# A change to a kernel

A Trainium2 kernel in Tile. Each change is traced through the code before it is run; then its result is given, and at the end why.

## The inputs

From the reference program:

~~~python
D_MODEL = 1024
BATCH = 1
SEQ = 256
DEPTH = 2
PLE_DIM = 256
N_HEADS = 16
HEAD_DIM = 64
ATT_DIM = N_HEADS * HEAD_DIM
NSA_KV_HEADS = 4
NSA_KV_DIM = NSA_KV_HEADS * HEAD_DIM
CMP_BLOCK = 32
CMP_STRIDE = 16
CMP_HIDDEN = 256
SEL_BLOCK = 64
SEL_TOPN = 16
WINDOW = 512
NSA_Q_BLOCK = 64
NSA_PROJ = ATT_DIM + 6 * NSA_KV_DIM + 3 * N_HEADS
MOBA_KV_HEADS = 4
MOBA_KV_DIM = MOBA_KV_HEADS * HEAD_DIM
MOBA_BLOCK = 256
MOBA_TOPK = 3
MOBA_Q_BLOCK = 16
N_GROUPS = 4
EXPERTS_PER_GROUP = 8
N_EXPERTS = N_GROUPS * EXPERTS_PER_GROUP
TOPK_IN_GROUP = 2
D_EXPERT = 128
NORM_EPS = 1e-6
FORCED_SCORE = 1e9
DEPTH_2 = 4
N_MIXERS = 3
N_SUB = 3
D_FF = 2816
MACARON_W = 0.5
N_A = (DEPTH_2 + 2) // 3
N_B = (DEPTH_2 + 1) // 3
N_C = DEPTH_2 // 3
N_A_VRES = max(N_A - 1, 0)
RW_HEAD = 64
RW_HEADS = D_MODEL // RW_HEAD
RW_DECAY_LORA = max(32, int(round(1.8 * D_MODEL ** 0.5 / 32)) * 32)
RW_AAA_LORA = max(32, int(round(1.8 * D_MODEL ** 0.5 / 32)) * 32)
RW_GN_EPS = 64e-5
MB_GROUPS = 8
def setup_inputs(seed=0):
    out = dict(first_inputs(seed))
    for name, value in second_inputs(seed + 1).items():
        if name != "x":
            out[name + "_2"] = value
    return out
def setup_inputs(seed=0):
    import zlib
    import numpy as np
    out = dict(_drawn_inputs(seed))
    spreads = {}
    factors = {'a_ck_pos': 3.877,
     'k_norm_shared': 2.956,
     'b_q_norm': 2.739,
     'moe_b_expert': 2.916,
     'rw_w1_2': 8.0,
     'rw_w2_2': 8.0,
     'rw_a0_2': 8.0,
     'rw_k_k_2': 4.356,
     'rw_k_a_2': 4.149,
     'rw_ln_w_2': 7.653,
     'rw_ln_b_2': 8.0,
     'rw_v0_2': 8.0,
     'rw_v1_2': 3.424,
     'rw_v2_2': 3.397,
     'mb_conv_b_2': 8.0,
     'mb_D_2': 5.038,
     'mb_norm_g_2': 5.744,
     'sw_q_norm_2': 8.0,
     'sw_k_norm_2': 8.0,
     'sw_sinks_2': 200.0}
    for name, (base, spread) in spreads.items():
        noise = np.random.default_rng([zlib.crc32(name.encode()), seed]).standard_normal(out[name].shape)
        drawn = base * np.exp(spread * noise) if base else spread * noise
        out[name] = jnp.asarray(drawn.astype(out[name].dtype))
    for name, factor in factors.items():
        out[name] = (out[name] * factor).astype(out[name].dtype)
    return out
~~~

## The kernel

This version passes the check below. Parts that the changes do not touch are left out, as marked.

~~~python
import numpy as np
from contextlib import ExitStack
import concourse.bass as bass
import concourse.bacc as bacc
import concourse.tile as tile
from concourse import mybir
from concourse.bass_utils import run_bass_kernel_spmd
FT = mybir.dt.float32
I32 = mybir.dt.int32
FR = mybir.dt.float32r
AF = mybir.ActivationFunctionType
OP = mybir.AluOpType
AX = mybir.AxisListType
PSUM = bass.MemoryType.PSUM
DRAM = bass.MemoryType.DRAM
D, S, FF = 1024, 256, 2816
# ... lines 17 to 63 left out
VC, NV = vec_layout()
# ... lines 65 to 69 left out
    two = lambda v: np.concatenate([v, v]).reshape(128, 1)
# ... lines 71 to 105 left out
def _consts():
# ... lines 107 to 112 left out
    hs = np.zeros((128, 30), np.float32)
# ... lines 114 to 129 left out
CC, NCST = {}, 0
# ... lines 131 to 133 left out
def _alibi():
# ... lines 135 to 142 left out
    cb = np.full((2, 128, 16, 32), -1e30, np.float32)
# ... lines 144 to 149 left out
def prepare(x):
    x = {k: np.asarray(v) for k, v in x.items()}
    A = {}
# ... lines 153 to 164 left out
    for c in ("k", "v"):
        A[f"c{c}1"] = np.ascontiguousarray(x[f"a_c{c}_w1"][0].reshape(2, 8, 128, 256).transpose(0, 2, 1, 3)).reshape(2, 128, 2048)
        w2 = x[f"a_c{c}_w2"][0]
        if c == "k":
            w2 = np.concatenate([w2, w2], 1)
# ... lines 170 to 181 left out
    A["adaw"] = np.ascontiguousarray(x["ada_w_2"].reshape(4, D, 36, 2, 128).transpose(0, 2, 4, 3, 1)).reshape(4, 36, 128, 2048)
# ... lines 183 to 188 left out
    for j in range(2):
        A[f"l1a{j}"] = _tiles(l1[j][:, :128], 128)[0]
        A[f"l1b{j}"] = _tiles(l1[j][:, 128:], l1[j].shape[1] - 128)[0]
        w2 = [_pad_rows(x["rw_w2_2"][j], 0, 128), _pad_rows(x["rw_a2_2"][j], 64, 128),
              x["rw_g2_2"][j, :128], _pad_rows(x["rw_g2_2"][j, 128:], 0, 128)]
        if j:
            w2.append(_pad_rows(x["rw_v2_2"][0], 32, 128))
        A[f"l2{j}"] = np.ascontiguousarray(np.stack(w2))
# ... lines 197 to 210 left out
class Kern:
    def __init__(self, tc, A, out, ctx, nd=44, ns=10):
        self.tc, self.nc, self.A, self.out = tc, tc.nc, A, out
# ... lines 214 to 222 left out
        self.pt = ep(name="pt", bufs=2, space=PSUM)
# ... lines 224 to 237 left out
        cc = lambda n: self.cst[:, CC[n][0]:CC[n][0] + CC[n][1]]
        self.cc = cc
        self.ident, self.ones = cc("ident"), cc("ones")
# ... lines 241 to 244 left out
        self.gap, self.nready = 0, 2
# ... lines 246 to 251 left out
        self.eps, self.junk = (self.cp.tile([128, 1], FT, name=n) for n in ("eps", "junk"))
        nc.vector.memset(self.eps, EPS)
# ... lines 254 to 257 left out
        self.bg, self.ready, self.rate, self.arate, self.acc, self.since, self.ahead, self.spare = [], [], 0.0, 0.0, 0.0, 0, False, True
        self.mod, self.after, self.nx = {}, [], []
        self.nst, self.begin = 8, False
    def v(self, name, k=0, n=1):
        return self.vec[:, VC[name] + k:VC[name] + k + n]
    def hsel(self, t):
        return self.cc("hsel")[:, 14 - 2 * t:30 - 2 * t]
    def d(self, name, dt=FT):
        return self.dp.tile([128, 516], dt, name=name, tag="d")[:, :512]
    def t2(self, name, dt=FT):
        return self.tp.tile([128, 512], dt, name=name, tag="t2")
# ... lines 269 to 272 left out
    def ps(self, name="ps"):
        return self.pp.tile([128, 512], FT, name=name, tag="ps")
    def ptile(self, name="pt"):
        return self.pt.tile([128, 512], FT, name=name, tag="pt")
    def otile(self, name="po"):
        return self.po.tile([128, 512], FT, name=name, tag="po")
    def mm(self, out, lhsT, rhs, start=True, stop=True):
        self.nc.tensor.matmul(out, lhsT, rhs, start=start, stop=stop)
    def raw(self, ap, n):
        r = self.buffer()
        self.nc.sync.dma_start(r[:, :n], ap)
        return r
    def buffer(self, first=False):
        if first:
            return self.rawp.tile([128, 2048], FT, name="raw", tag="raw")
        self.turn += 1
        if self.ahead and self.turn % 2:
            return self.big("raw")
        return self.rawp.tile([128, 2048], FT, name="raw", tag="raw")
    def wtile(self, ap, n, k):
        r = self.raw(ap, n) if ap is not None else self.first
        H = self.hp.tile([128, 2048], FR, name="wH", tag="wH")
        L = self.hp.tile([128, 2048], FR, name="wL", tag="wL")
        cuts = lambda c: [(a, min(n, a + c)) for a in range(0, n, c)]
        parts = lambda c: cuts((k + c - 1) // c * (n // k))
# ... lines 298 to 304 stand in the diff
        if self.skip:
            self.skip -= 1
            return
        self.acc += self.rate if rate is None else rate
        while self.acc >= 1:
# ... lines 310 to 316 stand in the diff
        while self.ready:
            self.ada_run()
    def mm3(self, out, W, c0, c1, X, start=True, stop=True):
        H, L = W
        K = H.shape[1]
        for k in range(K):
            XH, XL = X[k]
            self.mm(out, H[:, k, c0:c1], XH, start and k == 0, False)
            self.mm(out, H[:, k, c0:c1], XL, False, False)
        for k in range(K):
            self.mm(out, L[:, k, c0:c1], X[k][0], False, stop and k == K - 1)
    def mm3s(self, outs, W, X):
        H, L = W
        K = H.shape[1]
        for out, c0, c1 in outs:
            for k in range(K):
                self.mm(out, H[:, k, c0:c1], X[k][0], k == 0, False)
                self.mm(out, H[:, k, c0:c1], X[k][1], False, False)
        for out, c0, c1 in outs:
            for k in range(K):
                self.mm(out, L[:, k, c0:c1], X[k][0], False, k == K - 1)
    def mm3w(self, out, W, c0, c1, X, start=True, stop=True):
        H, L = W
        K = H.shape[1]
        for k in range(K):
            self.mm(out, H[:, k, c0:c1], X[k], start and k == 0, False)
        for k in range(K):
            self.mm(out[:, :256], L[:, k, c0:c1], X[k][:, :256], False, stop and k == K - 1)
    def mm3t(self, out, W, c0, c1, X, qt):
        H, L = W
        K = H.shape[1]
        q = slice(qt * 128, qt * 128 + 128)
        for k in range(K):
            XH, XL = X[k]
            self.mm(out, XH[:, q], H[:, k, c0:c1], k == 0, False)
            self.mm(out, XL[:, q], H[:, k, c0:c1], False, False)
        for k in range(K):
            self.mm(out, X[k][0][:, q], L[:, k, c0:c1], False, k == K - 1)
    def fr_list(self, name, n):
        out = []
        for a in range(0, n, 2):
            h, l = self.d(name + "H", FR), self.d(name + "L", FR)
            for b in range(min(2, n - a)):
                out.append((h[:, b * 256:b * 256 + 256], l[:, b * 256:b * 256 + 256]))
        return out
    def split(self, dst, src):
        self.nc.scalar.activation(dst[0], src, AF.Copy)
        self.nc.vector.tensor_tensor(dst[1], src, dst[0], OP.subtract)
    def stat(self, k):
# ... lines 366 to 370 left out
        if self.nst == 1:
            nc.scalar.activation(self.ssum, self.X[:, k], AF.Square)
            self.tail = [self.ssum]
        else:
            sq = self.t2("sq")[:, :256]
            nc.scalar.activation(sq, self.X[:, k], AF.Square)
            if self.nst <= self.npool:
                nc.gpsimd.tensor_tensor(self.ssum, self.ssum, sq, OP.add)
            else:
                self.tail.append(sq)
        if self.nst == self.npre_sqrt:
            nc.scalar.activation(self.junk, self.ssum[:, 0:1], AF.Sqrt)
        if self.nst == 8:
            st = self.st = self.pss.tile([128, 512], FT, name="st", tag="st")
            self.mm(st[:, 0:2], self.zero[:, 0:1].to_broadcast([128, 128]), self.zero[:, 0:2], True, False)
            for n, t in enumerate(self.tail):
                for q in range(2):
                    self.mm(st[:, q:q + 1], t[:, q * 128:q * 128 + 128], self.ones[:, 0:1], False, n == len(self.tail) - 1 and q == 1)
    def rstd(self):
        r = self.s("r", 2)
        self.nc.scalar.activation(r, self.st[:, 0:2], AF.Sqrt, bias=self.eps, scale=1.0 / D)
        self.nc.vector.reciprocal(r, r)
        return r
    def rstd_b(self, both=False):
        r = self.rstd()
        p = self.ps("rb")
        for q in range(2):
            self.mm(p[:, q * 128:q * 128 + 128], r[:, q:q + 1].to_broadcast([128, 128]), self.ident)
# ... lines 399 to 401 left out
    def setup(self):
        self.nx = self.after.pop(0)() if self.after else []
        self.XN = [[] for _ in self.nx]
        self.xt = [None for _ in self.nx]
    def scaled(self, k):
        nc = self.nc
        for n, (g, b) in enumerate(self.nx):
# ... lines 409 to 411 left out
            if k % 2 == 0:
                self.xt[n] = [self.dp.tile([128, 516], FR, name=m, tag="d") for m in ("xnH", "xnL")]
                if b is not None:
                    h, l = (t.rearrange("p (c x) -> p c x", c=2)[:, :, 256:] for t in self.xt[n])
                    sh = b(k, 2).unsqueeze(2).to_broadcast([128, 2, 2])
                    nc.gpsimd.tensor_copy(h, sh)
                    nc.gpsimd.tensor_tensor(l, sh, h, OP.subtract)
# ... lines 419 to 422 left out
            else:
                nc.scalar.activation(h[:, :256], self.X[:, k], AF.Copy, scale=g(k))
            nc.vector.scalar_tensor_tensor(l[:, :256], self.X[:, k], g(k), h[:, :256], op0=OP.mult, op1=OP.subtract)
            self.XN[n].append((h, l))
    def routed(self, k, g):
        nc = self.nc
        if k == 0:
            self.wr = self.d("wr")
            nc.scalar.dma_start(self.wr[:, :288], self.A["rout"][self.imoe])
            self.rt, self.XT, self.U = self.ptile("rt"), [], []
        if k % 2 == 0:
            self.U.append(self.d("u"))
# ... lines 435 to 474 left out
    def resid(self, k, src, gate=None):
# ... lines 476 to 483 left out
    def q_proj(self, ap, X, rb=None, half=None):
# ... lines 485 to 504 left out
        W = self.wtile(ap[0], 2048, 8)
        for w in range(4):
# ... lines 507 to 511 left out
            if w < 3:
                W = self.wtile(ap[w + 1], 2048, 8)
            if w == 2:
                apply(0, r)
            sq = self.t2("qsq")
# ... lines 517 to 526 left out
    def load_sel(self, n):
        out = []
        for i in range(n):
            a = self.d("sel")
            self.nc.scalar.dma_start(a[:32], self.A["sel"][i])
            out.append(a)
        return lambda t: out[t // 4][:32, (t % 4) * 128:(t % 4) * 128 + 128]
    def gain(self, kname, qname):
        g = self.s("gn", 1)
        self.nc.vector.scalar_tensor_tensor(g, self.v(kname), 0.125, self.v(qname), op0=OP.mult, op1=OP.mult)
        return g
    def k_proj(self, ap, X, g, rs=None):
        nc = self.nc
        W = self.wtile(ap, 2048, 8)
# ... lines 541 to 543 left out
        sq = self.t2("ksq")
        if rs is None:
            nc.scalar.activation(sq, p, AF.Square)
        else:
            for q in range(2):
                nc.scalar.activation(sq[:, q * 256:q * 256 + 256], p[:, q * 256:q * 256 + 256], AF.Square, scale=rs[:, q:q + 1])
        r = self.s("kr", 8)
        nc.vector.tensor_reduce(r, sq.rearrange("p (a b) -> p a b", b=64), AX.X, OP.add)
        nc.scalar.activation(r, r, AF.Sqrt, bias=self.eps, scale=1.0 / 64)
        nc.vector.reciprocal(r, r)
        if rs is not None:
            nc.vector.tensor_tensor(r.rearrange("p (q h) -> p q h", q=2), r.rearrange("p (q h) -> p q h", q=2),
                                    rs.unsqueeze(2).to_broadcast([128, 2, 4]), OP.mult)
        k = self.t2("k")
        nc.vector.tensor_tensor(k.rearrange("p (a b) -> p a b", b=64), p.rearrange("p (a b) -> p a b", b=64),
                                r.unsqueeze(2).to_broadcast([128, 8, 64]), OP.mult)
        def finish():
            pt = self.ptile()
            for pr in range(2):
                for q in range(2):
                    nc.tensor.transpose(pt[:, pr * 256 + q * 128:pr * 256 + q * 128 + 128],
                                        k[:, q * 256 + pr * 128:q * 256 + pr * 128 + 128], self.ident)
            out = []
            for pr in range(2):
                kp = self.d("KP")
                nc.gpsimd.memset(kp, 0.0)
                for h in range(2):
                    rows = slice(h * 64, h * 64 + 64)
                    nc.vector.tensor_scalar(kp[rows, h * 256:h * 256 + 256], pt[rows, pr * 256:pr * 256 + 256],
                                            g[rows], None, op0=OP.mult)
                out.append(kp.rearrange("p (h k) -> p h k", h=2))
            return out
        return finish
    def v_proj(self, ap, X, rs=None):
        W = self.wtile(ap, 2048, 8)
# ... lines 579 to 582 left out
        for q in range(2):
            self.nc.scalar.activation(v[:, q * 256:q * 256 + 256], p[:, q * 256:q * 256 + 256], AF.Copy, scale=1.0 if rs is None else rs[:, q:q + 1])
        return v.rearrange("p (q c) -> p q c", q=2)
    def pipe(self, units):
        live = []
        for u in units:
            live.append(u)
            live = [g for g in live if next(g, self) is not self]
            self.tick(self.arate)
        while live:
            live = [g for g in live if next(g, self) is not self]
    def attend(self, Q, branches, bias, sink=False, first=None):
# ... lines 595 to 597 left out
        def unit(t, q, bi):
            K, V, gate = branches[bi]
            pr = t // 4
            nk = 128 * (q + 1)
            p = self.ps("s").rearrange("p (h k) -> p h k", h=2)
            self.mm(p[:, :, :nk], Q[t][:, q * 128:q * 128 + 128], K[pr][:, :, :nk])
            yield
            sb = self.d("sb").rearrange("p (h k) -> p h k", h=2)
            m = self.s("m", 8)
            for h in range(2):
                b = bias(t, h)[:, 256 - nk:256]
# ... lines 609 to 613 left out
            if sink:
                nc.vector.tensor_tensor(m[:, 6:8], sk, m[:, 0:2], OP.subtract)
            yield
            for h in range(2):
                nc.scalar.activation(sb[:, h, :nk], sb[:, h, :nk], AF.Exp, bias=m[:, 2 + h:3 + h], accum_out=m[:, 4 + h:5 + h])
            if sink:
                nc.scalar.activation(m[:, 6:8], m[:, 6:8], AF.Exp)
            yield
# ... lines 622 to 625 left out
            nc.vector.reciprocal(m[:, 4:6], m[:, 4:6])
# ... lines 627 to 630 left out
            pt = self.ptile()
            for h in range(2):
                for kt in range(q + 1):
                    nc.tensor.transpose(pt[:, (h * (q + 1) + kt) * 128:(h * (q + 1) + kt) * 128 + 128],
                                        sb[:, h, kt * 128:kt * 128 + 128], self.ident)
            yield
            P = self.d("PT")
            n = 2 * (q + 1) * 128
            nc.scalar.activation(P[:, :n], pt[:, :n], AF.Copy)
            if bi == 0:
                acc[t, q] = self.otile()[:, :128]
                if first is not None:
                    first(acc[t, q], t, q)
            po = acc[t, q]
            for h in range(2):
                g = 2 * pr + h
                for kt in range(q + 1):
                    self.mm(po[h * 64:h * 64 + 64], V[:, kt, g * 64:g * 64 + 64],
                            P[:, (h * (q + 1) + kt) * 128:(h * (q + 1) + kt) * 128 + 128],
                            first is None and bi == 0 and kt == 0, bi == len(branches) - 1 and kt == q)
# ... lines 651 to 656 stand in the diff
        out = []
        for i in range(8):
            a = self.d("al")
            self.nc.sync.dma_start(a, self.A["alibi"][i])
            out.append(a)
        return lambda t, h: out[t][:, h * 256:h * 256 + 256]
    def narrow(self, ap, n, X):
        W = self.wtile(ap, 8 * n, 8)
# ... lines 665 to 744 stand in the diff
        src = []
        for w in range(2):
            W = self.wtile(A["nsa_kv"][w] if w else None, 2048, 8)
            p = self.ps()
            for m in range(2):
                self.mm3(p[:, m * 256:m * 256 + 256], W, m * 128, m * 128 + 128, X)
            if w == 0:
                self.first_stat()
                rs, rb = self.rstd_b(True)
                nc.vector.tensor_copy(self.identR, self.ident)
                nc.vector.tensor_copy(self.sumR, self.cc("sum4"))
            b = self.d("cT")
# ... lines 757 to 775 stand in the diff
        pt = self.ptile()
        for q in range(2):
            nc.tensor.transpose(pt[:, q * 64:q * 64 + 48], sg[:48, q * 128:q * 128 + 128], self.ident[:48, :48])
# ... lines 779 to 785 stand in the diff
            b = self.d("cb")
            nc.scalar.dma_start(b, A["cmpb"][q])
            cb.append(b)
        PC = {}
        def compressed(h):
            for q in range(2):
                p = self.ps("sc")[:, :256]
                for t in range(4):
                    self.mm(p[:, t * 64:t * 64 + 64], Q[4 * h + t][:, q * 128:q * 128 + 128], KC[:, h * 64:h * 64 + 64])
                sc = self.t2("sc")[:, :256]
                v3 = sc.rearrange("p (s n) -> p s n", s=8)
                nc.vector.tensor_tensor(sc, p, cb[q][:, h * 256:h * 256 + 256], OP.add)
                m = self.s("cm", 16)
                nc.vector.tensor_reduce(m[:, :8], v3, AX.X, OP.max)
                nc.vector.tensor_scalar(m[:, :8], m[:, :8], -1e20, None, op0=OP.max)
                nc.vector.tensor_tensor(v3, v3, m[:, :8].unsqueeze(2).to_broadcast([128, 8, 32]), OP.subtract)
# ... lines 802 to 804 left out
                nc.vector.reciprocal(m[:, 8:16], m[:, 8:16])
                nc.vector.tensor_tensor(m[:, 8:16], m[:, 8:16], G[q][:, 8 * h:8 * h + 8], OP.mult)
                nc.vector.tensor_tensor(v3, v3, m[:, 8:16].unsqueeze(2).to_broadcast([128, 8, 32]), OP.mult)
                pt = self.ptile()
                for b in range(2):
                    nc.tensor.transpose(pt[:, b * 128:b * 128 + 128], sc[:, b * 128:b * 128 + 128], self.ident)
                pc = self.d("PC")[:, :256]
                nc.scalar.activation(pc, pt[:, :256], AF.Copy)
                PC[h, q] = pc
        Kw = self.k_proj(A["nsa_kv"][4], X, self.gain("ak2", "aq"), rs)
# ... lines 815 to 817 left out
        bias = self.load_alibi()
        Kw = Kw()
        compressed(1)
        def first(po, t, q):
            o = (t // 4) * 256 + (t % 2) * 128
            self.mm(po, VCS[:, o:o + 128], PC[t // 4, q][:, (t // 2 % 2) * 128:(t // 2 % 2) * 128 + 128], True, False)
# ... lines 824 to 827 left out
        O = self.attend(Q, [(Ks, Vs, gate(1)), (Kw, Vw, gate(2))], bias, first=first)
        self.moe_pre(0)
        self.out_proj("nsa_o", A["nsa_o"], O, spare=2)
    def moba(self):
        A = self.A
# ... lines 833 to 835 left out
        K = self.k_proj(A["mo_kv"][0], Xk, self.gain("ks", "bq"), rs)
        rest()
        V = self.v_proj(A["mo_kv"][1], Xk, rs)
        bias = self.load_alibi()
        K = K()
        O = self.attend(Q, [(K, V, None)], bias)
        self.moe_pre(1)
        self.out_proj("mo_o", A["mo_o"], O, spare=2)
    def swa(self, i):
        A = self.A
        X = self.adaln(i, 1)
        Q, rest = self.q_proj(A["swq"], X)
        K = self.k_proj(A["swkv"][0], X, self.gain("sk", "sq"))
# ... lines 849 to 855 left out
    def mraw(self, n, ap):
        kinds = ("raw", "wH", "wL", "raw", "wH", "wL", "raw", "big", "big", "big", "d", "d", "d")
        k = kinds[n] if n < 13 else kinds[(n - 14) % 13]
        if k == "d":
            t = [self.d("mp") for _ in range(4)]
# ... lines 861 to 863 left out
        pool = {"raw": self.rawp, "wH": self.hp, "wL": self.hp, "big": self.bp}[k]
# ... lines 865 to 868 left out
        A = self.A
        return [A["mgu"][i, 4 * Q + e] if e < 4 else A["mdn"][i, 4 * Q + 2 * e - 8:4 * Q + 2 * e - 6].rearrange("e p c -> p e c")
                for Q in range(8) for e in range(6)]
    def moe_pre(self, i):
        self.pre = [None] * 10
        for ap in self.moe_loads(i)[10:14]:
            t = [self.d("mp") for _ in range(4)]
            for c in range(4):
                self.nc.sync.dma_start(t[c], ap[:, c * 512:c * 512 + 512] if len(ap.shape) == 2 else ap[:, c // 2, c % 2 * 512:c % 2 * 512 + 512])
            self.pre.append(t)
    def moe(self, i):
        nc, A = self.nc, self.A
        self.ahead = self.spare = False
# ... lines 882 to 890 left out
        pt = self.ptile()
        for q in range(2):
            nc.tensor.transpose(pt[:, q * 64:q * 64 + 36], lg[:36, q * 128:q * 128 + 128], self.ident[:36, :36])
# ... lines 894 to 896 left out
        at = lambda o, n: z[:, o:o + 2 * n].rearrange("p (q n) -> p q n", q=2)
        bc = lambda t, n: t.to_broadcast([128, 2, n])
        l3, e4, pen = at(0, 36), at(72, 4), at(80, 4)
        gm, gs, t0, m1, m2, w1, w2 = (at(88 + 2 * c, 1) for c in range(7))
        el, o1, o2, tmp, cw, rs = (at(112 + 64 * c, 32) for c in range(6))
        tt, red = nc.vector.tensor_tensor, nc.vector.tensor_reduce
        c2 = lambda n, k: self.cc(n)[:, :k].unsqueeze(1).to_broadcast([128, 2, k])
        for q in range(2):
            nc.vector.scalar_tensor_tensor(l3[:, q], pt[:, q * 64:q * 64 + 36], r[:, q:q + 1], self.v(f"rb{i}", 0, 36), op0=OP.mult, op1=OP.add)
# ... lines 906 to 931 left out
        pr = self.ptile("rank")
        on = self.ones[:, 0:1].to_broadcast([128, 128])
        self.mm(pr[:, 0:64], self.cc("ls"), tmp.rearrange("p q n -> p (q n)"), True, False)
        self.mm(pr[:, 32:64], on, asg[:, 0], False, True)
        nc.vector.scalar_tensor_tensor(w1, w2, 1.0, gs, op0=OP.add, op1=OP.mult)
# ... lines 937 to 943 left out
        G = [None] * 4
# ... lines 945 to 960 left out
        def gather(b):
# ... lines 962 to 982 left out
            for e in range(4):
                rows = slice(32 * e, 32 * e + 32)
                tt(c[rows, :, 1], pc[rows, :, 2 + 2 * e], pc[rows, :, 3 + 2 * e], OP.add)
            SC[b] = c
        def experts(Q):
# ... lines 988 to 998 left out
            pt = self.ptile("hT")
# ... lines 1000 to 1012 left out
        def scatter(Q):
            pt = self.ptile("gt")
# ... lines 1015 to 1038 left out
        def plan():
            y, z = self.s("more", 64), self.s("more", 64)
            cnt, xb, cum, idx, off = y[:, 0:32], y[:, 32:64], z[:, 0:32], z[:, 32:48], z[:, 48:64]
            T = self.t2("T").rearrange("p (b e) -> p b e", b=16)
# ... lines 1043 to 1078 left out
        for Q in range(8):
# ... lines 1080 to 1094 left out
            for n in range(len(WT), min(48, 6 * Q + 6 + 14)):
                WT.append(self.mraw(n, loads[n]))
# ... lines 1097 to 1100 left out
    def moe_block(self, block, off, rs, cw, Xt, rt):
# ... lines 1102 to 1104 left out
        for q in range(2):
            nc.vector.tensor_tensor(s[:, q:q + 1], rs[:, q, bass.ds(e, 1)], off, OP.subtract)
# ... lines 1107 to 1109 left out
        for q in range(2):
            for g in (gf, gr):
                nc.vector.tensor_scalar(g[:, q * 32:q * 32 + 32], self.cc("i32"), s[:, q:q + 1], None, op0=OP.is_equal)
# ... lines 1113 to 1119 left out
        pg = self.ptile("lg")
        for q in range(2):
            nc.tensor.transpose(pg[:32, q * 128:q * 128 + 128], gf[:, q * 32:q * 32 + 32], self.ident)
# ... lines 1123 to 1132 left out
        self.mm(pe[:32, :256], self.cc("sum4"), x4[:, :256])
        pc = self.ptile("lc")
# ... lines 1135 to 1138 left out
        nc.scalar.activation(t[:32, :128], pe[:32, :128], AF.Silu, scale=s[:32, 7:8])
        nc.vector.scalar_tensor_tensor(t[:32, :128], pe[:32, 128:256], s[:32, 6:7], t[:32, :128], op0=OP.mult, op1=OP.mult)
        ph = self.ptile("lh")
        nc.tensor.transpose(ph[:, :32], t[:32, :128], self.ident[:32, :32])
        nc.vector.tensor_copy(t[:, 128:160], ph[:, :32])
        ys = []
        for h in range(2):
# ... lines 1146 to 1149 left out
            ys.append(yy)
        for w in range(4):
            po = self.otile("lsc")
# ... lines 1153 to 1157 left out
    def ple(self, i):
        nc, A = self.nc, self.A
# ... lines 1160 to 1163 left out
        for w in range(4):
            W = self.wtile(A["pg"][i, w], 2048, 8)
            pg, pj = self.ps("pg"), self.otile("pj")
# ... lines 1167 to 1171 left out
            nc.vector.tensor_tensor(sg.rearrange("p (m c) -> p m c", m=2), pg.rearrange("p (m c) -> p m c", m=2),
                                    rb.unsqueeze(1).to_broadcast([128, 2, 256]), OP.mult)
# ... lines 1174 to 1177 left out
    def ada_start(self):
        nc, A = self.nc, self.A
# ... lines 1180 to 1182 left out
        self.cb = self.cp.tile([128, D], FT, name="cb")
        for h in range(2):
            p = self.otile("cb")
            for k in range(4):
                self.mm(p[:, k * 128:k * 128 + 128], c[:, 4 * h + k:4 * h + k + 1].to_broadcast([128, 128]), self.ident)
            nc.vector.tensor_copy(self.cb[:, h * 512:h * 512 + 512], p)
        self.raws = {}
    def ada_queue(self, i):
        self.raws[i] = self.cp.tile([128, 2, 72], FT, name=f"modr{i}", tag="modr", bufs=2)
        self.mod[i] = self.cp.tile([128, 72], FT, name=f"mod{i}")
        self.nc.sync.dma_start(self.mod[i], self.A["adab"][i])
        self.bg += [(i, b) for b in range(36)]
    def ada_load(self):
        if self.bg:
            i, b = self.bg.pop(0)
            w = self.buffer() if self.rate else self.big("raw")
            self.nc.sync.dma_start(w, self.A["adaw"][i, b])
            self.ready.append((i, b, w))
    def ada_run(self):
        if not self.ready and self.spare:
            self.ada_load()
# ... lines 1204 to 1214 stand in the diff
            self.ada_run()
        m = self.mod[i][:, s * 24:s * 24 + 24]
        for h in range(2):
            nc.vector.tensor_tensor(m, m, self.raws[i][:, h, s * 24:s * 24 + 24], OP.add)
        nc.vector.scalar_tensor_tensor(m[:, 8:16], m[:, 8:16], 1.0, self.v(f"ng{i}{s}", 0, 8), op0=OP.add, op1=OP.mult)
        if s != 1:
            nc.vector.tensor_scalar(m[:, 16:24], m[:, 16:24], 0.5, None, op0=OP.mult)
    def shift(self, i, s):
        return lambda k: self.mod[i][:, s * 24 + k:s * 24 + k + 1]
    def scale(self, i, s):
        return lambda k: self.mod[i][:, s * 24 + 8 + k:s * 24 + 9 + k]
    def gate(self, i, s):
        return lambda k: self.mod[i][:, s * 24 + 16 + k:s * 24 + 17 + k]
    def adaln(self, i, s):
        return self.norm_split(self.rstd_b(), self.scale(i, s), self.shift(i, s))
    def lora_rows(self, p, W, c0, c1, row, xs, k):
        self.mm(p[row:row + c1 - c0], W[:, k, c0:c1], xs, k == 0, k == 7)
    def rwkv(self, i, j):
        nc, A = self.nc, self.A
# ... lines 1234 to 1243 left out
        LC = self.big("lc")
        nc.gpsimd.memset(LC[:, 0:1], 0.0)
        h, dx = [], []
        for w in range(4):
            a, b = self.d("h"), self.d("dx")
            for m in range(2):
                k = 2 * w + m
                u = self.t2("u")[:, :256]
                nc.vector.scalar_tensor_tensor(u, self.X[:, k], self.scale(i, 1)(k), rb, op0=OP.mult, op1=OP.mult)
                nc.scalar.activation(a[:, m * 256:m * 256 + 256], u, AF.Identity, bias=self.shift(i, 1)(k))
            a3, b3 = (t.rearrange("p (m t) -> p m t", m=2) for t in (a, b))
            nc.vector.tensor_tensor(b3[:, :, 1:], a3[:, :, :255], a3[:, :, 1:], OP.subtract)
            nc.vector.tensor_scalar(b3[:, :, 0:1], a3[:, :, 0:1], -1.0, None, op0=OP.mult)
            h.append(a)
            dx.append(b)
        def mixes(c):
            t = [self.d("mx") for _ in range(4)]
# ... lines 1261 to 1270 left out
        def proj(widx, X, name, out):
            for w in range(4):
                W = self.wtile(A["rkv"][j, widx, w], 2048, 8)
# ... lines 1274 to 1277 left out
                out.append(o)
                if name == "v" and vres:
                    f = self.t2("vf")
                    nc.scalar.dma_start(f, self.vfd[w])
                    nc.vector.tensor_tensor(f, f, p, OP.subtract)
# ... lines 1283 to 1286 left out
                yield
        def lora2(W, X, base, name, dst=None):
            out = []
            for w in range(4):
                p = self.ps()
                o = self.d(name) if dst is None else dst[:, w * 512:w * 512 + 512]
                for m in range(2):
                    k = 2 * w + m
                    for n, (ww, x) in enumerate(zip(W, X)):
                        self.mm(p[:, m * 256:m * 256 + 256], ww[:, k * 128:k * 128 + 128], x, n == 0, n == len(W) - 1)
                    if base is not None:
                        nc.scalar.activation(o[:, m * 256:m * 256 + 256], p[:, m * 256:m * 256 + 256], AF.Sigmoid, bias=base(k))
                if base is None:
                    nc.scalar.activation(o, p, AF.Copy)
                out.append(o)
            return out
        n2 = 192 if vres else 160
        l2 = lambda c: self.raw(A[f"l2{j}"][c], 1024)
        kt, r, v, sv = [], [], [], None
        kproj = proj(1, mixed(2, "kx"), "k", kt)
        next(kproj)
        l1a = self.raw(A[f"l1a{j}"], 1024)[:, :1024].rearrange("p (k c) -> p k c", k=8)
        xw, xa = mixes(1), mixes(4)
        next(kproj)
        p1 = self.otile("l1")
# ... lines 1312 to 1318 left out
        next(kproj)
        a = lora2([l2(1)], [tw], lambda k: vj("a0", k), "a")
        rproj = proj(0, mixed(0, "rx"), "r", r)
        next(kproj)
# ... lines 1323 to 1326 left out
        st = self.otile("kst")
        for w in range(4):
            sq = self.t2("sq")
            for m in range(2):
                k = 2 * w + m
                sl = slice(m * 256, m * 256 + 256)
                nc.scalar.activation(sq[:, sl], kt[w][:, sl], AF.Square, scale=vj("k_k", k))
# ... lines 1334 to 1345 left out
        def prep(w):
# ... lines 1347 to 1363 left out
            for m in range(2):
# ... lines 1365 to 1369 left out
                for hh in range(2):
                    rows = slice(hh * 64, hh * 64 + 64)
# ... lines 1372 to 1377 left out
        def inter(w):
            for k in (2 * w, 2 * w + 1):
# ... lines 1380 to 1389 left out
                for hh in range(2):
                    rows = slice(hh * 64, hh * 64 + 64)
                    nc.scalar.activation(x4(am)[rows, :, 0:64], x4(pe_)[rows, :, hh * 64:hh * 64 + 64], AF.Copy)
                AM.append(am)
        def reads(w):
            for m in range(2):
                k, sl = 2 * w + m, slice(m * 256, m * 256 + 256)
                pt = self.ptile()
# ... lines 1398 to 1405 left out
            for m in range(2):
                for c in range(4):
                    for hh in range(2):
                        rows = slice(hh * 64, hh * 64 + 64)
# ... lines 1410 to 1469 left out
        for rows, c0 in ((slice(0, 128), 0), (slice(32, 64), 32), (slice(96, 128), 32)):
# ... lines 1471 to 1484 left out
        for _ in lt:
            pass
        bd = [self.big("bd")]
        nc.gpsimd.memset(bd[0], 0.0)
        two = (nc.vector.tensor_copy, lambda o, i: nc.scalar.activation(o, i, AF.Copy))
# ... lines 1490 to 1501 left out
        bd = [t.rearrange("p (m x) -> p m x", m=16) for t in bd]
        for half in range(2):
            h16 = slice(16 * half, 16 * half + 16)
            for q in range(4):
                rows = slice(32 * q, 32 * q + 32)
# ... lines 1507 to 1528 left out
        def values(c):
            SV = SU[c] = self.big("sv")[:, :1024]
            for hf in range(2):
                pt = self.ptile("pv")
# ... lines 1533 to 1536 left out
        def solve(c):
# ... lines 1538 to 1541 left out
            else:
                S = self.d("SP")
# ... lines 1544 to 1547 left out
                for hf in range(2):
                    z4 = Z[c % 2][hf].rearrange("p (k h v) -> p k h v", k=4, h=2)
                    for hh in range(2):
                        rows = slice(hh * 64, hh * 64 + 64)
# ... lines 1552 to 1569 left out
        def read(c):
            SV = SU[c]
            py = self.otile("py")
            for k in range(8):
                rows, w, m = slice(k % 2 * 64, k % 2 * 64 + 64), k // 2, k % 2
# ... lines 1575 to 1580 left out
            yc, sq = self.t2("yc"), self.t2("ysq")
# ... lines 1582 to 1587 left out
        def back(c, yc):
            pt = self.ptile("pyt")
# ... lines 1590 to 1623 left out
    def mamba(self, i):
        nc, A = self.nc, self.A
# ... lines 1626 to 1629 left out
        de, one = mt[1][:32, 256:], mt[1][:32, :256]
# ... lines 1631 to 1648 left out
        pt = self.ptile()
        for n, src in enumerate((ac[:, :128], ac[:, 128:], dt[:, :128], dt[:, 128:], de[:, :128])):
# ... lines 1651 to 1657 left out
        W = load()
        def renew():
            nonlocal W
            W = load()
# ... lines 1662 to 1680 left out
        pr = lambda T, g: T[g // 2][:, (g % 2) * 256:(g % 2) * 256 + 256]
# ... lines 1682 to 1684 left out
        def inside(g, xs):
            B, C = pr(Bs, g), pr(Cs, g)
            out = []
            for c in range(2):
                q = slice(c * 128, c * 128 + 128)
                pc = self.ps("cb")
# ... lines 1691 to 1699 left out
                cb, xd = self.t2("cbm"), self.t2("xd")
# ... lines 1701 to 1705 left out
                G = self.d("G")
# ... lines 1707 to 1719 left out
        def group(g, xs, z):
# ... lines 1721 to 1723 left out
            for c in range(2):
                q = slice(c * 128, c * 128 + 128)
                cb, xd, G = out[c]
# ... lines 1727 to 1731 left out
                py = self.otile("py")
# ... lines 1733 to 1745 left out
            sq = self.t2("ysq")
# ... lines 1747 to 1772 left out
        ps = {}
# ... lines 1774 to 1805 left out
        for _ in normed(1, chain(1)):
# ... lines 1807 to 1809 left out
    def ffn(self, i, s):
        nc, A = self.nc, self.A
# ... lines 1812 to 1815 left out
        G = [self.d("g", FR) for _ in range(NF)]
# ... lines 1817 to 1823 left out
        for j in range(NF):
            W = self.wtile(A["fin"][n, j], 2048, 8)
# ... lines 1826 to 1836 left out
            else:
                H, L = W
# ... lines 1839 to 1854 left out
        for dd in range(8):
            p = self.ps()
            for h in range(2):
                W = self.wtile(A["fout"][n, dd, h], 11 * 128, 11)
# ... lines 1859 to 1868 left out
    def first_stat(self):
# ... lines 1870 to 1872 left out
        for k in range(8):
            sq = self.t2("sq")[:, :256]
# ... lines 1875 to 1893 left out
    K.after = [lambda: by("ln_mix0"), moe(0), lambda: by("ln_ple0"), lambda: by("kv_norm", "ln_mix1"), moe(1), lambda: by("ln_ple1"), ada(0, 0)]
# ... lines 1895 to 1898 left out
        K.ahead = True
        K.rate, K.arate = K.rates[i]
        K.nsa() if i == 0 else K.moba()
        K.moe(i)
        K.ahead = True
        K.ple(i)
    for i in range(4):
        K.rate, K.arate = K.rates[2 + 3 * i]
        K.ffn(i, 0)
        K.rate, K.arate = K.rates[3 + 3 * i]
# ... lines 1909 to 1914 left out
        K.ahead = True
        K.rate, K.arate = K.rates[4 + 3 * i]
        K.ffn(i, 2)
def kernel(**inputs):
    A = prepare(inputs)
# ... lines 1920 to 1927 left out
def emit(tc, A, out, stages=None, nd=44, hook=None):
# ... lines 1929 to 1935 left out
~~~

## The check

Each version is built for the chip and then run in the instruction-level simulator with its race detector on. The run must end, and the outputs must be finite and agree with the reference within bounds. A version can fail by a data race, a semaphore race, a deadlock, NaN or inf, wrong values, a read of memory that it has not written, or a refusal by the build. The simulator fills memory that was never written with NaN and refuses most reads of bytes that still belong to an earlier tile. Tile gives a tile its slot at its first write; tiles of one tag take their slots in the order in which the code first writes them, while other ready work may be reordered; a deadlock over slots is found when the kernel is built. The race detector takes semaphore waits and drains, with what follows from them, as order. Queue order serves between TensorE's matmuls and transposes, except in the row-tile case below; on another engine it does not order a compute instruction's write after an earlier compute instruction's read, whatever the distance. It also counts as data races, when nothing orders them, two engines on one PSUM bank and 32-partition quadrant, reads included; two matmuls from different row tiles of one tiling mode into one bank and quadrant; and two Pool instructions in which different Q7 cores both read or both write the same 16 partitions, the cores being counted from each operand's start partition. A wait on an engine's compute instruction covers its earlier compute instructions. Most reads of SBUF or PSUM bytes last written under another tensor's name are refused, padding included.

## Change 1, to the kernel above

~~~diff
--- before.py
+++ after.py
@@ -298,7 +298,7 @@
         for a, b in parts(self.cut):
             self.nc.scalar.activation(H[:, a:b], r[:, a:b], AF.Copy)
         for a, b in parts(self.cutl):
-            self.nc.vector.tensor_tensor(L[:, a:b], r[:, a:b], H[:, a:b], OP.subtract)
+            self.low_ins = self.nc.vector.tensor_tensor(L[:, a:b], r[:, a:b], H[:, a:b], OP.subtract).ins
         self.tick()
         return (H[:, :n].rearrange("p (k c) -> p k c", k=k), L[:, :n].rearrange("p (k c) -> p k c", k=k))
     def tick(self, rate=None):
@@ -310,7 +310,7 @@
             self.acc -= 1
             self.ada_run()
         self.since += 1
-        if self.ahead and self.since > self.gap and len(self.ready) < self.nready:
+        if self.rate and self.ahead and self.since > self.gap and len(self.ready) < self.nready:
             self.ada_load()
     def hold(self):
         self.ahead = False
@@ -651,6 +651,9 @@
             if bi == len(branches) - 1:
                 yield
                 self.split((OUT[t][0][:, q * 128:q * 128 + 128], OUT[t][1][:, q * 128:q * 128 + 128]), po)
+        if not self.rate:
+            for _ in range(2):
+                self.ada_load()
         self.pipe(unit(t, q, bi) for t in range(8) for q in range(2) for bi in range(len(branches)))
         return OUT
     def load_alibi(self):
@@ -665,80 +668,82 @@
         p = self.ps()
         self.mm3(p[:n, :256], W, 0, n, X)
         return p
-    def compress(self, c, src, norm_g):
-        nc = self.nc
-        pos = self.v("pos" + c, 0, 32)
-        blk = [self.d("blk") for _ in range(2)]
-        for hi in range(2):
-            for g in range(4):
-                rows = slice((g % 2) * 64, (g % 2) * 64 + 64)
-                tok = src[rows, (g // 2) * 256:(g // 2) * 256 + 256].rearrange("p (n r) -> p r n", r=16)
-                for par in range(2):
-                    o = blk[hi][par * 64:par * 64 + 64, :480].rearrange("p (l m) -> p l m", l=8)
-                    nc.vector.tensor_tensor(o[:, :, g * 15:g * 15 + 15], tok[:, par::2, hi:hi + 15],
-                                            pos[rows, 16 * hi + par:16 * hi + 16:2].unsqueeze(2).to_broadcast([64, 8, 15]), OP.add)
-        yield
+    def compress(self, srcs, norm_g):
+        nc, blks = self.nc, []
+        for c, src in zip("kv", srcs):
+            pos = self.v("pos" + c, 0, 32)
+            blk = [self.d("blk") for _ in range(2)]
+            for hi in range(2):
+                for g in range(4):
+                    rows = slice((g % 2) * 64, (g % 2) * 64 + 64)
+                    tok = src[rows, (g // 2) * 256:(g // 2) * 256 + 256].rearrange("p (n r) -> p r n", r=16)
+                    for par in range(2):
+                        o = blk[hi][par * 64:par * 64 + 64, :480].rearrange("p (l m) -> p l m", l=8)
+                        nc.vector.tensor_tensor(o[:, :, g * 15:g * 15 + 15], tok[:, par::2, hi:hi + 15],
+                                                pos[rows, 16 * hi + par:16 * hi + 16:2].unsqueeze(2).to_broadcast([64, 8, 15]), OP.add)
+            blks.append(blk)
+            yield
         p = self.ps()
         for hi in range(2):
-            w1 = self.raw(self.A[f"c{c}1"][hi], 2048)
+            w1 = [self.raw(self.A[f"c{c}1"][hi], 2048) for c in "kv"]
             for lc in range(8):
-                self.mm(p[:60, :256], blk[hi][:, lc * 60:lc * 60 + 60], w1[:, lc * 256:lc * 256 + 256], hi + lc == 0, hi == 1 and lc == 7)
+                for n in range(2):
+                    self.mm(p[n * 64:n * 64 + 60, :256], blks[n][hi][:, lc * 60:lc * 60 + 60], w1[n][:, lc * 256:lc * 256 + 256], hi + lc == 0, hi == 1 and lc == 7)
         hid = self.t2("hid")
-        nc.scalar.activation(hid[:60, :256], p[:60, :256], AF.Gelu_apprx_tanh)
+        for n in range(2):
+            nc.scalar.activation(hid[n * 64:n * 64 + 60, :256], p[n * 64:n * 64 + 60, :256], AF.Gelu_apprx_tanh)
+        w2 = self.raw(self.A["ck2"], 256)
+        w2v = self.raw(self.A["cv2"], 128)
+        hpad = self.d("hpad")
+        nc.gpsimd.memset(hpad, 0.0)
         yield
         pt = self.ptile()
+        for n in range(2):
+            r = slice(n * 64, n * 64 + 60)
+            for b in range(2):
+                nc.tensor.transpose(pt[:, n * 128 + b * 64:n * 128 + b * 64 + 60], hid[r, b * 128:b * 128 + 128], self.ident[r, r])
+        hT = [pt[:, n * 128:n * 128 + 128].rearrange("p (c m) -> p c m", c=2)[:, :, :60] for n in range(2)]
+        h = self.t2("hT")[:, :128].rearrange("p (c m) -> p c m", c=2)
+        nc.vector.tensor_copy(h[:, :, :60], hT[0])
+        hv = hpad.rearrange("p (c a t h n) -> p c a t h n", c=2, a=2, t=2, h=2)
+        hs = hT[1].rearrange("p c (a h n) -> p c a h n", a=2, h=2)
+        for t2 in range(2):
+            for hh in range(2):
+                for b in range(2):
+                    nc.vector.tensor_copy(hv[:, b, :, t2, hh, :15], hs[:, b, :, hh])
+        yield
+        q = self.ps()
         for b in range(2):
-            nc.tensor.transpose(pt[:, b * 64:b * 64 + 60], hid[:60, b * 128:b * 128 + 128], self.ident[:60, :60])
-        hT = pt[:, :128].rearrange("p (c m) -> p c m", c=2)[:, :, :60]
-        if c == "k":
-            w2 = self.raw(self.A["ck2"], 256)
-            h = self.t2("hT")[:, :128].rearrange("p (c m) -> p c m", c=2)
-            nc.vector.tensor_copy(h[:, :, :60], hT)
-            yield
-            q = self.ps()
-            for b in range(2):
-                self.mm(q[:, :60], w2[:, b * 128:b * 128 + 128], h[:, b, :60], b == 0, b == 1)
-            sq = self.t2("csq")
-            nc.scalar.activation(sq[:, :60], q[:, :60], AF.Square)
-            kc = self.t2("kc")
-            nc.vector.tensor_scalar(kc[:, :60], q[:, :60], norm_g, None, op0=OP.mult)
-            yield
-            q2 = self.ps()
-            self.mm(q2[:, :60], self.cc("bd"), sq[:, :60])
-            r = self.t2("cr")
-            nc.scalar.activation(r[:, :60], q2[:, :60], AF.Sqrt, bias=self.eps, scale=1.0 / 64)
-            nc.vector.reciprocal(r[:, :60], r[:, :60])
-            out = self.d("KC")
-            nc.gpsimd.memset(out[:, :128], 0.0)
-            o = out[:, :128].rearrange("p (a h n) -> p a h n", a=2, h=2)
-            for h in range(2):
-                rows = slice(h * 64, h * 64 + 64)
-                a = kc[rows, :60].rearrange("p (a h n) -> p a h n", a=2, h=2)[:, :, h]
-                b = r[rows, :60].rearrange("p (a h n) -> p a h n", a=2, h=2)[:, :, h]
-                nc.vector.tensor_tensor(o[rows, :, h, :15], a, b, OP.mult)
-            yield out
-            return
-        w2 = self.raw(self.A["cv2"], 128)
-        hpad = self.d("hpad")
-        nc.gpsimd.memset(hpad, 0.0)
-        hv = hpad.rearrange("p (c a t h n) -> p c a t h n", c=2, a=2, t=2, h=2)
-        hs = hT.rearrange("p c (a h n) -> p c a h n", a=2, h=2)
-        for t2 in range(2):
-            for h in range(2):
-                for b in range(2):
-                    nc.vector.tensor_copy(hv[:, b, :, t2, h, :15], hs[:, b, :, h])
-        yield
-        out = self.d("VC")
-        nc.gpsimd.memset(out, 0.0)
+            self.mm(q[:, :60], w2[:, b * 128:b * 128 + 128], h[:, b, :60], b == 0, b == 1)
+        sq = self.t2("csq")
+        nc.scalar.activation(sq[:, :60], q[:, :60], AF.Square)
+        kc = self.t2("kc")
+        nc.vector.tensor_scalar(kc[:, :60], q[:, :60], norm_g, None, op0=OP.mult)
+        VC_ = self.d("VC")
+        nc.gpsimd.memset(VC_, 0.0)
         for pr in range(2):
             q = self.ps()
             for b in range(2):
-                self.mm(q[:, :64], hpad[:, b * 256 + pr * 128:b * 256 + pr * 128 + 128], w2[:, b * 64:b * 64 + 64], b == 0, b == 1)
+                self.mm(q[:, :64], hpad[:, b * 256 + pr * 128:b * 256 + pr * 128 + 128], w2v[:, b * 64:b * 64 + 64], b == 0, b == 1)
             for t2 in range(2):
-                for h in range(2):
-                    rows = slice(t2 * 64 + h * 32, t2 * 64 + h * 32 + 32)
-                    nc.vector.tensor_copy(out[rows, pr * 256 + t2 * 128 + h * 64:pr * 256 + t2 * 128 + h * 64 + 64], q[rows, :64])
-        yield out
+                for hh in range(2):
+                    rows = slice(t2 * 64 + hh * 32, t2 * 64 + hh * 32 + 32)
+                    nc.vector.tensor_copy(VC_[rows, pr * 256 + t2 * 128 + hh * 64:pr * 256 + t2 * 128 + hh * 64 + 64], q[rows, :64])
+        yield
+        q2 = self.ps()
+        self.mm(q2[:, :60], self.cc("bd"), sq[:, :60])
+        r = self.t2("cr")
+        nc.scalar.activation(r[:, :60], q2[:, :60], AF.Sqrt, bias=self.eps, scale=1.0 / 64)
+        nc.vector.reciprocal(r[:, :60], r[:, :60])
+        out = self.d("KC")
+        nc.gpsimd.memset(out[:, :128], 0.0)
+        o = out[:, :128].rearrange("p (a h n) -> p a h n", a=2, h=2)
+        for hh in range(2):
+            rows = slice(hh * 64, hh * 64 + 64)
+            a = kc[rows, :60].rearrange("p (a h n) -> p a h n", a=2, h=2)[:, :, hh]
+            b = r[rows, :60].rearrange("p (a h n) -> p a h n", a=2, h=2)[:, :, hh]
+            nc.vector.tensor_tensor(o[rows, :, hh, :15], a, b, OP.mult)
+        yield out, VC_
     def nsa(self):
         nc, A = self.nc, self.A
         X = self.XN[0]
@@ -757,19 +762,16 @@
             nc.vector.tensor_tensor(b.rearrange("p (m c) -> p m c", m=2), p.rearrange("p (m c) -> p m c", m=2),
                                     rb.unsqueeze(1).to_broadcast([128, 2, 256]), OP.mult)
             src.append(b)
-        ck = self.compress("k", src[0], self.gain("ak0", "aq"))
-        cv = self.compress("v", src[1], None)
-        next(ck)
+        comp = self.compress(src, self.gain("ak0", "aq"))
+        next(comp)
         Ks = self.k_proj(A["nsa_kv"][2], X, self.gain("ak1", "aq"), rs)
-        next(cv)
-        next(ck)
+        next(comp)
         Vs = self.v_proj(A["nsa_kv"][3], X, rs)
-        next(cv)
-        next(ck)
+        next(comp)
         Ks = Ks()
-        next(ck)
-        next(cv)
+        next(comp)
         p = self.narrow(A["nsa_g"], 48, X)
+        next(comp)
         sg = self.t2("sg")
         nc.vector.tensor_tensor(sg[:48, :256], p[:48, :256], rb[:48], OP.mult)
         nc.scalar.activation(sg[:48, :256], sg[:48, :256], AF.Sigmoid)
@@ -779,7 +781,7 @@
         G = self.s("G0", 48), self.s("G1", 48)
         for q in range(2):
             nc.vector.tensor_copy(G[q], pt[:, q * 64:q * 64 + 48])
-        KC, VCS = next(ck), next(cv)
+        KC, VCS = next(comp)
         Q, rest = self.q_proj(A["nsa_q"], X, rb)
         cb = []
         for q in range(2):
@@ -1204,11 +1206,12 @@
         if self.ready:
             i, b, w = self.ready.pop(0)
             self.since = 0
-            for h in range(2):
-                for m in range(2):
-                    wm = w[:, m * D + h * 512:m * D + h * 512 + 512]
-                    self.nc.vector.tensor_tensor_reduce(wm, wm, self.cb[:, h * 512:h * 512 + 512], 1.0, 0.0, OP.mult, OP.add,
-                                                        self.raws[i][:, h, 2 * b + m:2 * b + m + 1])
+            with self.tc.issue_after(self.low_ins):
+                for h in range(2):
+                    for m in range(2):
+                        wm = w[:, m * D + h * 512:m * D + h * 512 + 512]
+                        self.nc.vector.tensor_tensor_reduce(wm, wm, self.cb[:, h * 512:h * 512 + 512], 1.0, 0.0, OP.mult, OP.add,
+                                                            self.raws[i][:, h, 2 * b + m:2 * b + m + 1])
     def ada_done(self, i, s):
         nc = self.nc
         while any(u[0] == i and u[1] < 12 * s + 12 for u in self.ready + self.bg):
~~~

### Trace

1. Hunks in order.
- `wtile`: stores the last `L` instruction in `self.low_ins`; no data change.
- `tick`: `ada_load` now also needs `self.rate` nonzero; buffers of tags "raw" and "big".
- `attend`: two `ada_load` calls when `rate` is 0; these take `self.big("raw")`.
- `compress`: k and v are merged. One PSUM tile `p` (tag "ps") holds k at partitions 0..59 and v at 64..123. One `hid` ("t2") and one `pt` ("pt", columns 0..255) serve both. `w1` is two buffers from `self.raw` per `hi`; `w2`, `w2v` and `hpad` move before a yield.
- `nsa`: the `next` calls follow the single generator; one more after `narrow`.
- `ada_run`: four `tensor_tensor_reduce` under `tc.issue_after(self.low_ins)`.

2. Yield count. Yields: after k blocks (1), after v blocks (2), after the `hpad` memset (3), after the `hv` copies (4), after the `VC_` copies (5), `yield out, VC_` (6). `nsa` calls `next(comp)` five times, then `KC, VCS = next(comp)`. Six against six, and the order of the pair matches.

3. First-layer matmuls. `p[n * 64:n * 64 + 60, :256]` with `start = hi + lc == 0`. Trip hi=0, lc=0, n=0 starts on partitions 0..59, quadrants 0 and 1. n=1 starts on 64..123, quadrants 2 and 3. Does the second start clear the bits of the first group? The Trainium skill, PSUM — Partial Sum Buffer, states that a first matmul clears the bits of its bank only on the quadrants it writes, and that groups in different quadrants are independent. The k bits survive. Trip hi=0, lc=4 and the last trip hi=1, lc=7 accumulate. Both operands span all 128 partitions from partition 0, so the two groups differ in column position only. No row-tile pair arises here.

4. Gelu. `hid[n * 64:n * 64 + 60, :256]` from the same rows of `p`: written 0..59 and 64..123, ScalarE from PSUM to SBUF, start partitions 0 and 64. Rows 60..63 and 124..127 stay unwritten, and the transposes read `hid[r, ...]` with `r = slice(n*64, n*64+60)`, which avoids them.

5. The transposes into `pt`. `pt = self.ptile()` is `[128, 512]` fp32, 2048 bytes per partition, exactly one bank.
- n=0, b=0: out `pt[:, 0:60]`, in `hid[0:60, 0:128]`, `ident[0:60, 0:60]`.
- n=0, b=1: out `pt[:, 64:124]`, in `hid[0:60, 128:256]`.
- n=1, b=0: out `pt[:, 128:188]`, in `hid[64:124, 0:128]`, `ident[64:124, 64:124]`.
- n=1, b=1: out `pt[:, 192:252]`, in `hid[64:124, 128:256]`.
The values are sound: the identity block at rows and columns 64..123 is an identity, data and identity share their start partition, and the columns are disjoint. The question is the row position. The Trainium skill, TensorE: Matmul & The Clock Gate, states that a transpose is a matmul and that the row of the tile position follows the partition where the operands start in SBUF. The n=0 pair contracts over 60 partitions from 0, the n=1 pair over 60 partitions from 64: same shape, hence one tiling mode, two different row tiles. All four outputs are `pt[:, ...]`, all four quadrants of one bank.

6. Is anything ordering n=0, b=1 before n=1, b=0? They are neighbours on the TensorE queue. The n=1 transposes wait for the second Gelu, a ScalarE instruction; that activation depends on the matmuls into `p`, not on the n=0 transposes. No engine reads `pt` between them: the first reader, `tensor_copy(h[:, :, :60], hT[0])`, is traced after all four, and nothing in the n=1 transposes waits on it. Their column ranges do not overlap, so no data dependency links them, and Tile gives two TensorE instructions queue order only. The check does not accept queue order across row tiles and counts two matmuls from different row tiles of one mode into one bank and quadrant as a race. The Trainium skill, PSUM — Partial Sum Buffer, likewise leaves synchronisation between row tiles to software. The old code used `hid[:60]` at row 0 alone, with a separate `pt` per call. This pair is new and unordered: a PSUM bank conflict.

7. Readers of `pt`. `hT[0]` is columns 0..59 and 64..123; `hT[1]` is 128..187 and 192..251. All are written in step 5. Both `h` and the `hv` copies are on VectorE, so no second engine reads the bank. `hpad` is zeroed by the GpSimd memset in SBUF before the copies into it.

8. Second layer. `q[:, :60]` from `w2` and `h[:, b, :60]`; `sq` on ScalarE and `kc` on VectorE read one bank, which Tile serialises within a tensor. The name `q` is rebound in the `pr` loop only after `sq` and `kc` are traced. `w2v[:, b*64:b*64+64]` covers 0..127 of the 128 loaded columns. `r` is a slice in stage 4 and a tile in stage 6, with no use across. The tail reads `sq[:, :60]` and `kc[rows, :60]`, both written in stage 5.

9. Slot pressure. Two `w1` buffers are live together. `w2` and `w2v` are loaded before yield 3 and read only after yield 4; between lie `v_proj`'s `wtile` load and `Ks()`. That load needs a third buffer, alternating between "raw" and "big" when `ahead` is set. The list `kinds` in `mraw` names "raw" three times, but the `bufs` of `rawp`, `bp` and `tp` stand in left-out lines, so a slot deadlock can be neither shown nor excluded. `sq` and `kc` hold two "t2" slots across `sg` only, and `sg` is released by its transposes before `cr`. PSUM: `p` of `narrow` stays live over three `ps()` tiles, each consumed before the next is needed, so two slots serve.

10. `low_ins`. `ada_run` is reached from `tick`, which in `wtile` follows the assignment, so the name exists from the first `wtile` on. The edge points from later-traced VectorE work to an earlier-traced instruction, and `L` does not read `w` or `raws`; no cycle forms from that edge.

11. Loads. With `rate` 0, `tick` no longer loads; `attend` loads two items, and `ada_done` loops on `ada_run`, which loads when `not self.ready and self.spare`. Every block still runs before `raws` is read. Two "big" slots are held from `attend` on; the rate table and pool size are left out.

12. Weighing. The row-tile conflict of steps 5 and 6 is present on every schedule and lies early in `nsa`. A slot deadlock (steps 9 and 11) would be met earlier, at build, but is only possible and rests on no printed line. The forecast is a failure by a data race: the transposes from `hid[0:60]` and `hid[64:124]` writing one `pt` bank without a wait.

Verdict before the run: it fails with a data race (chance of passing: 14 in 100).

### Result

The version failed with a data race.

~~~text
PsumBankConflict: PSUM bank conflict (core 0): PE WRITE(pt_539) and the earlier PE WRITE(pt_539) both use PSUM bank 4, partitions 0-31, and nothing orders them: the earlier instruction is PE instruction #262 and engine PE is only synchronized with PE instructions through #244. PSUM collision: two Tensor Engine matmuls from different row tiles (stationary operands at SBUF partitions 0 and 64, tiling mode 64x128) write the same PSUM bank quadrant (partitions 0-127 and 0-127) without ordering. The PE array runs different row tiles of one tiling mode concurrently; on trn2 this is NRT error 1004 (PSUM_COLLISION) at 4 or more fp32 columns per matmul and silently wrong sums at 1-2 columns.
Prior Instruction I-541 :  PE Matmult out=[dt.float32@pt_539_set+64:[[512, 128], [1, 60]]] in=[dt.float32@cst_98_set:[[719, 60], [1, 60]], dt.float32@hid_517_set+128:[[512, 60], [1, 128]]] start_tensor_calc=True stop_tensor_calc=True is_transpose=True tile_size=(64, 128) tile_position=(0, 0) 
Current Instruction I-542 :  PE Matmult wait:S[Activation_49]>=40 out=[dt.float32@pt_539_set+128:[[512, 128], [1, 60]]] in=[dt.float32@cst_98_set+46080:[[719, 60], [1, 60]], dt.float32@hid_517_set+32768:[[512, 60], [1, 128]]] start_tensor_calc=True stop_tensor_calc=True is_transpose=True tile_size=(64, 128) tile_position=(64, 0) 
~~~

## Trying a fix

Steps 5 and 6 found it: I-541 is their n=0, b=1 transpose (`pt_539`+64, row 0) and I-542 their n=1, b=0 transpose (+128, row 64), both in bank 4. The repair must separate the banks; one PSUM tile per row half does so.

~~~diff
--- before.py
+++ after.py
@@ -698,10 +698,10 @@
         nc.gpsimd.memset(hpad, 0.0)
         yield
-        pt = self.ptile()
+        pt = [self.ptile() for _ in range(2)]
         for n in range(2):
             r = slice(n * 64, n * 64 + 60)
             for b in range(2):
-                nc.tensor.transpose(pt[:, n * 128 + b * 64:n * 128 + b * 64 + 60], hid[r, b * 128:b * 128 + 128], self.ident[r, r])
-        hT = [pt[:, n * 128:n * 128 + 128].rearrange("p (c m) -> p c m", c=2)[:, :, :60] for n in range(2)]
+                nc.tensor.transpose(pt[n][:, b * 64:b * 64 + 60], hid[r, b * 128:b * 128 + 128], self.ident[r, r])
+        hT = [pt[n][:, :128].rearrange("p (c m) -> p c m", c=2)[:, :, :60] for n in range(2)]
         h = self.t2("hT")[:, :128].rearrange("p (c m) -> p c m", c=2)
         nc.vector.tensor_copy(h[:, :, :60], hT[0])
~~~

Each row tile now writes its own bank, and both transposes within a tile share one row position. Pool `pt` has `bufs=2`; `Ks()` finishes reading its tile before this stage is traced, so two live tiles fit. The merged first layer uses different column tiles from partition 0 and ran before the message. A later fault hidden by the first, in raw buffers or the loads in `attend`, remains possible but less likely. Chance of passing: 86 in 100.

The patched version passed the check.

The pass confirms that separate `pt` tiles close the collision and that the build finds slots for both; the version was not run on a chip. The patch cures the fault without a wait between the two row tiles. Separate banks were not the only repair, as the try's "must" has it: a wait between the two row tiles would also have ordered the writes. It gives up one shared bank: `pt` has `bufs=2`, so both slots are taken until the copies have read them. The merged layers and the `low_ins` edge stay, proven by no run of their own. The forecast's remaining doubt about raw buffers and loads rested on left-out pool sizes and rates.

## Why change 1 failed

The rule, given by the message and by the page that step 6 names: different row tiles of one tiling mode must not write one bank and quadrant unsynchronised, disjoint columns or not. Before the change the transposes read `hid[:60, ...]` with `self.ident[:60, :60]`, one row tile, where queue order serves. The fault matters on a chip too: that page reports error 1004 from 4 fp32 columns per matmul, and these write 60 (not run on a chip).

The trace in hindsight. Steps 5 and 6 decided it and hold. One side point of step 9 is false: `nsa` calls `v_proj` before the third `next(comp)`, so its `wtile` load comes before the loads of `w2` and `w2v`; what lies between those loads and their use is `Ks()` and the `wtile` load of `narrow`. The verdict does not rest on it. Step 11's statement that with `rate` 0 `tick` no longer loads holds only as long as `arate` is 0 too: `pipe` calls `self.tick(self.arate)`, which adds `arate` to `acc` and with a nonzero `arate` can so reach `ada_run`, and that loads when `ready` is empty and `spare` is set. Only the direct `ada_load` call in `tick` is shut off. Steps 9 and 11 rested on left-out pool sizes and rates; the build went through, so the slot deadlock they left open did not arise. The patched version keeps the interleaved k and v groups in `p` and the `low_ins` edge, which bears out steps 3 and 10 in the simulator.

To carry over. When a merge stacks two operands at SBUF partitions 0 and 64 and feeds them to matmuls or transposes, list each one's start partition, tiling mode, output bank and output quadrants: different row tiles of one tiling mode must not write one bank and quadrant unordered, even at disjoint columns; separate PSUM tiles, or a wait or an explicit drain between them, are cures.
